# A change to a kernel

A Trainium2 kernel in Tile for eight cores. Each change is traced through the code before it is run; then its result is given, and at the end why.

## The inputs

From the reference program:

~~~python
D_MODEL = 2048
BATCH = 1
SEQ = 512
DEPTH = 2
CHUNK = 64
N_META = 16
D_A = D_MODEL // 2
CONV_WIDTH = 31
H_B = 8
DH_B = D_MODEL // (2 * H_B)
D_C = D_MODEL // 8
H_IDX = 16
D_IDX = 64
TOPK_MAX = 256
Q_BLOCK = 128
N_BUCKETS = 32
MAX_DISTANCE = 128
D_MIX_EVEN = D_A + H_B * DH_B
EVEN_SPLITS = (D_A, D_A, D_A, H_B * DH_B, D_C, H_B * DH_B, H_IDX * D_IDX, D_IDX, H_IDX)
P_EVEN = sum(EVEN_SPLITS)
H_C = 16
DK_C = D_MODEL // H_C
DV_C = D_MODEL // H_C
D_REC = H_C * DK_C
N_EVEN = (DEPTH + 1) // 2
N_ODD = DEPTH // 2
RMS_EPS = 1e-6
LN_EPS = 1e-5
NEG_INF = -1e30
kernel_name = 'chunk_causal_hybrid_conv_dsa_hgrn2'
_drawn_inputs = setup_float32
def setup_float32(seed: int = 0) -> dict:
    key = jax.random.key(0)
    ks = jax.random.split(key, 20)
    nrm = lambda k, shape, s: jax.random.normal(k, shape, jnp.float32) * s
    return {
        'x': nrm(ks[0], (BATCH, SEQ, D_MODEL), 1.0),
        'meta_tokens': nrm(ks[1], (N_META, D_MODEL), 1.0),
        'norm_gain': 1.0 + nrm(ks[2], (DEPTH, D_MODEL), 0.02),
        'final_norm_gain': 1.0 + nrm(ks[3], (D_MODEL,), 0.02),
        'rel_bias_table': nrm(ks[4], (N_BUCKETS, H_B), 0.5),
        'w_in_even': nrm(ks[5], (N_EVEN, D_MODEL, P_EVEN), D_MODEL ** -0.5),
        'conv_w': nrm(ks[6], (N_EVEN, CONV_WIDTH, D_A), CONV_WIDTH ** -0.5),
        'conv_b': nrm(ks[7], (N_EVEN, D_A), 0.01),
        'conv_ln_gain': 1.0 + nrm(ks[8], (N_EVEN, D_A), 0.02),
        'conv_ln_bias': nrm(ks[9], (N_EVEN, D_A), 0.01),
        'kv_norm_gain': 1.0 + nrm(ks[10], (N_EVEN, D_C), 0.02),
        'w_uk': nrm(ks[11], (N_EVEN, H_B, D_C, DH_B), D_C ** -0.5),
        'w_uv': nrm(ks[12], (N_EVEN, H_B, D_C, DH_B), D_C ** -0.5),
        'w_out_even': nrm(ks[13], (N_EVEN, D_MIX_EVEN, D_MODEL), D_MIX_EVEN ** -0.5),
        'w_in_odd': nrm(ks[14], (N_ODD, D_MODEL, 4 * D_REC), D_MODEL ** -0.5),
        'lb_logits': nrm(ks[15], (DEPTH, D_REC), 0.1),
        'rec_norm_gain': 1.0 + nrm(ks[16], (N_ODD, D_REC), 0.02),
        'w_out_odd': nrm(ks[17], (N_ODD, D_REC, D_MODEL), D_REC ** -0.5),
    }
def setup_float32(seed=0):
    import zlib
    import numpy as np
    out = dict(_drawn_inputs(seed))
    spreads = {}
    factors = {'norm_gain': 2.893,
     'final_norm_gain': 8.64,
     'conv_b': 8.0,
     'conv_ln_gain': 31.73,
     'conv_ln_bias': 58.231,
     'kv_norm_gain': 8.0,
     'lb_logits': 8.0,
     'rec_norm_gain': 25.773}
    for name, (base, spread) in spreads.items():
        noise = np.random.default_rng([zlib.crc32(name.encode()), seed]).standard_normal(out[name].shape)
        drawn = base * np.exp(spread * noise) if base else spread * noise
        out[name] = __import__('jax').numpy.asarray(drawn.astype(out[name].dtype))
    for name, factor in factors.items():
        out[name] = (out[name] * factor).astype(out[name].dtype)
    return out
def setup_inputs():
    return {k: jnp.asarray(v).astype(jnp.bfloat16) for k, v in setup_float32(0).items()}
~~~

## The kernel

This version passes the check below. Parts that the changes do not touch are left out, as marked.

~~~python
import math
import ml_dtypes
import numpy as np
import concourse.bass as bass
from concourse import mybir
BF = mybir.dt.bfloat16
F32 = mybir.dt.float32
ALU = mybir.AluOpType
ACT = mybir.ActivationFunctionType
AX = mybir.AxisListType
T = 528
D = 2048
NJ = 66
ALLAX = ("core_a", "core_b", "hbm")
NEG = -1.0e30
MARK = -3.0e38
VLEN = 656
HALF = ((0, 272), (272, 256))
def input_shard_spec():
    return {
        "conv_w": (None, None, ALLAX),
        "conv_b": (None, ALLAX),
# ... lines 23 to 31 left out
def _bucket(rel):
    nb, max_exact = 16, 8
    ret = np.where(rel > 0, nb, 0)
    n = np.abs(rel)
    nf = np.maximum(n, 1).astype(np.float32)
    large = max_exact + (
        np.log(nf / np.float32(max_exact)) / np.float32(math.log(128 / max_exact)) * np.float32(nb - max_exact)
    ).astype(np.int32)
    large = np.minimum(large, nb - 1)
    return ret + np.where(n < max_exact, n, large)
def _chunk(t):
    return np.where(t < 16, 0, 1 + (t - 16) // 64)
class _Consts:
    def __init__(self):
        self.cols = []
        self.at = {}
        self.n = 0
    def add(self, name, a):
        full = np.zeros((128, a.shape[1]), np.float32)
        full[: a.shape[0]] = a
        self.at[name] = (self.n, a.shape[0], a.shape[1])
        self.cols.append(full)
        self.n += a.shape[1]
    def array(self):
        return np.concatenate(self.cols, 1)
# ... lines 57 to 96 left out
def kernel(tc, ins, outs):
    nc = tc.nc
    G = [list(range(8))]
    pid = nc.partition_id()
    V, S, P, PE = nc.vector, nc.scalar, nc.gpsimd, nc.tensor
    dma = nc.sync.dma_start
# ... lines 103 to 106 left out
    vtab = nc.dram_tensor("vtab_own", [8, VLEN], BF)
    def dbg(name, ap, shape, dt):
        if not DBG:
            return
        d = nc.dram_tensor("dbg_" + name, shape, dt)
        dma(out=d[:], in_=ap)
# ... lines 113 to 117 left out
    def gather(cc_pool_dst, src, pat):
        with tc.collective(replica_groups=G, shared_outs=[cc_pool_dst], sems=1) as cc:
            inc = cc.remote_dma_broadcast_einops(cc_pool_dst, src, remote_sem=cc.sems[0], repeat=pat)
            cc.wait_inc(cc.sems[0], inc, acquire=[cc_pool_dst])
    def a2a(dst, src):
        with tc.collective(replica_groups=G, shared_outs=[dst], sems=1) as cc:
            inc = cc.remote_dma_broadcast_einops(dst, src, remote_sem=cc.sems[0], rearrange="R p S f -> S p R f")
            cc.wait_inc(cc.sems[0], inc, acquire=[dst])
    per = tc.sbuf_pool(name="per", bufs=1)
    per_p = per.__enter__()
    ar_cm = tc.sbuf_pool(name="arena", bufs=1)
    ar = ar_cm.__enter__()
    def A(name, shape, dt, off):
        return ar.tile(shape, dt, name=name, offset=off)
    psw_cm = tc.psum_pool(name="psw", bufs=2)
    psw = psw_cm.__enter__()
    pso_cm = tc.psum_pool(name="pso", bufs=4)
    pso = pso_cm.__enter__()
    def wide():
        return psw.tile([128, 2, 512], F32, name="wide", tag="wide")
    def one():
        return pso.tile([128, 512], F32, name="one", tag="one")
    def oneb():
        return pso.tile([128, 1024], BF, name="oneb", tag="one")
    cbt = per_p.tile([128, cb.n], BF, name="cbt")
    cft = per_p.tile([128, cf.n], F32, name="cft")
    def B(name, rows=None, lo=0, hi=None):
        o, r, n = cb.at[name]
        return cbt[: (rows or r), o + lo : o + (n if hi is None else hi)]
    def F(name, rows=None, lo=0, hi=None):
        o, r, n = cf.at[name]
        return cft[: (rows or r), o + lo : o + (n if hi is None else hi)]
    mh = per_p.tile([128, 8], F32, name="mh")
    pv = per_p.tile([128, 64], F32, name="pv")
    wout1 = per_p.tile([128, 16, 256], BF, name="wout1")
    win2 = [None] * 4
    h = per_p.tile([128, 2, T], F32, name="h")
    rh1 = per_p.tile([128, T], F32, name="rh1")
    rs1 = per_p.tile([128, 8], F32, name="rs1")
    hg = [per_p.tile([128, 2, n], BF, name=f"hg{i}") for i, (_, n) in enumerate(HALF)]
    def rstd_cols(ss, n, scale, eps, pool, nm, eng=None):
        v = pool.tile([128, 8], F32, name=nm + "_v")
        r = pool.tile([128, 8], F32, name=nm + "_r")
        (eng or V).tensor_scalar(v[:, :n], ss, scale, eps, ALU.mult, ALU.add)
        P.tensor_tensor(r[:, :n], v[:, :n], mh[:, :n], ALU.pow)
        return r
    def bcast(dsts, cols, m, pool, nm, cp=None):
        hl = pool.tile([128, m, 2], BF, name=f"{nm}_hl")
        V.tensor_copy(hl[:, :, 0], cols)
        V.tensor_tensor(hl[:, :, 1], cols, hl[:, :, 0], ALU.subtract)
        pt = oneb()
        PE.transpose(pt[: 2 * m, :128], hl[:].rearrange("p a b -> p (a b)"), B("id"))
        rw = pool.tile([2 * m, 128], BF, name=f"{nm}_rw")
        (cp or S.copy)(rw[:], pt[: 2 * m, :128])
        for j, o in enumerate(dsts):
            PE.matmul(o, B("pair", 2 * m, lo=j, hi=j + 1).to_broadcast([2 * m, 128]), rw[:, : o.shape[-1]], start=True, stop=True)
    man = tc.manual_schedule()
    man.__enter__()
    with tc.sbuf_pool(name="l0", bufs=1) as l0:
        warm = l0.tile([1, 8], F32, name="warm")
        sso = l0.tile([128, 8], F32, name="sso")
        ub = l0.tile([128, 30 + T], BF, name="ub")
# ... lines 180 to 184 left out
        dma(out=cbt[:, 0:266], in_=cb_dram[:, 0:266])
        prow0 = l0.tile([16, 128], BF, name="prow0")
        prow = l0.tile([36, 128], BF, name="prow")
        prow2 = l0.tile([10, 128], BF, name="prow2")
        NP = {"g0": 0}
# ... lines 190 to 193 left out
        def prm(name, ap, rows, eng=nc.gpsimd):
            NP[name] = 16 + cur[0]
            if cur[0] < 36:
                eng.dma_start(out=prow[cur[0] : cur[0] + rows], in_=ap)
            else:
                eng.dma_start(out=prow2[cur[0] - 36 : cur[0] - 36 + rows], in_=ap)
            cur[0] += rows
# ... lines 201 to 205 left out
        def pc(name, i=0):
            return pv[:, NP[name] + i : NP[name] + i + 1]
# ... lines 208 to 222 left out
        dma(out=mt[:], in_=meta[:, :])
        dma(out=wkw[:], in_=w1v[:, :, 6400:6480])
        dma(out=cft[:], in_=cf_dram[:])
        wm = A("wm", [128, 5, 16, 128], BF, 112256)
        def load_wm(si):
            base = (0, 1024, 3072, 4352, 2048)[si]
            dma(out=wm[:, si], in_=w1v[:, :, bass.ds(pid * 128 + base, 128)])
        load_wm(0)
        load_wm(1)
        prm("lb", ins["lb_logits"].rearrange("a (k p) -> (a k) p", p=128), 4, nc.sync)
        prm("rg", ins["rec_norm_gain"][0].rearrange("(k p) -> k p", p=128), 2, nc.sync)
        prm("gf", ins["final_norm_gain"].rearrange("(k p) -> k p", p=128), 2, nc.sync)
        prm("g1", g0[1].rearrange("(r k p) -> r k p", r=8, p=128)[bass.ds(pid, 1)].rearrange("a k p -> (a k) p"), 2, nc.sync)
        pp0 = oneb()
        PE.transpose(pp0[:, :16], prow0[:], B("id", 16, hi=16))
        V.tensor_copy(pv[:, :16], pp0[:, :16])
        pp = oneb()
        PE.transpose(pp[:, :36], prow[:], B("id", 36, hi=36))
        cwh = l0.tile([128, 31], F32, name="cwh")
        V.tensor_copy(pv[:, 16:52], pp[:, :36])
        V.tensor_scalar(cwh[:], pv[:, NP["cw"] : NP["cw"] + 31], 0.5, None, ALU.mult)
        xoT = l0.tile([128, 16, 66], BF, name="xoT")
        junk = A("junk", [128, D], BF, 24960)
# ... lines 246 to 253 left out
        def xtrans(n):
# ... lines 255 to 266 left out
            else:
# ... lines 268 to 270 left out
                V.tensor_copy(xT[:, :, 0:16], pt[:, :256].rearrange("p (a b) -> p a b", b=16))
        gb_ = pv[:, 0:16].unsqueeze(2)
        def hilo(src, n, nm, o1, o2):
            prod = A(nm + "_pr", [128, 16, n], F32, o1)
            hl = A(nm + "_hl", [128, 2, 16, n], BF, o2)
            gb = gb_.to_broadcast([128, 16, n])
            def hi(q):
                ks_ = slice(8 * q, 8 * q + 8)
                V.tensor_tensor(prod[:, ks_], src[:, ks_], gb[:, ks_], ALU.mult)
                S.copy(hl[:, 0, ks_], prod[:, ks_])
            def lo(q):
                ks_ = slice(8 * q, 8 * q + 8)
                V.tensor_tensor(hl[:, 1, ks_], prod[:, ks_], hl[:, 0, ks_], ALU.subtract)
            return hl, hi, lo
        rrall = l0.tile([128, 8], F32, name="rrall")
        dg = A("cdiag", [128, 31, 128], BF, 96128)
        def taps(lo, hi):
            for i in range(lo, hi):
                P.tensor_scalar(dg[:, i], B("id"), cwh[:, i : i + 1], 1.0, ALU.mult, ALU.mult)
# ... lines 290 to 292 left out
        xog = l0.tile([128, 16, 66], BF, name="xog")
# ... lines 294 to 306 left out
        def qi_mm(hl, k0, k1):
            for k in range(k0, k1):
                PE.matmul(pq[:], wqi_hl[:, hl, k], xT[:, k, 16:T], start=(hl == 0 and k == 0), stop=(hl == 1 and k == 15))
        xn = A("xn", [128, 16, T], BF, 79232)
        def norm(k0, k1):
            for k in range(k0, k1):
                V.tensor_scalar(xn[:, k], xT[:, k], pc("g0", k), None, ALU.mult)
# ... lines 314 to 324 left out
        S.copy(qsend[:, :, 0], pqv)
        V.tensor_tensor(qsend[:, :, 1], pqv, qsend[:, :, 0], ALU.subtract)
        pk = one()
        for k in range(16):
            PE.matmul(pk[:66, :160], xoT[:, k], wkw_hl[:, :, k], start=(k == 0), stop=(k == 15))
        def project(si, halves=(0, 1), o=None):
            o = o or wide()
            for half in halves:
                for k in range(16):
                    PE.matmul(
                        o[:, half, :264], wm[:, si, k], xn[:, k, 264 * half : 264 * half + 264], start=(k == 0), stop=(k == 15)
                    )
            return o
        def v2(ap):
            return ap.rearrange("p (a b) -> p a b", a=2)
        def scaled(dst, o):
            V.tensor_tensor(v2(dst), o[:, :, :264], v2(rh0[:]), ALU.mult)
        kw = l0.tile([66, 80], F32, name="kw")
        kw0 = l0.tile([66, 80], F32, name="kw0")
        kn = l0.tile([66, 64], F32, name="kn")
        khl = l0.tile([66, 2, 2, 64], BF, name="khl")
        kmine = l0.tile([128, 132], BF, name="kmine")
# ... lines 347 to 349 left out
        V.tensor_copy(khl[:, 0], kn[:].unsqueeze(1).to_broadcast([66, 2, 64]))
        V.tensor_tensor(khl[:, 1], kn[:].unsqueeze(1).to_broadcast([66, 2, 64]), khl[:, 0], ALU.subtract)
        wv = kw[:, 64:80].rearrange("p (a b) -> p a b", b=2)
        wev = l0.tile([66, 2, 8], F32, name="wev")
# ... lines 354 to 360 left out
        rh0 = l0.tile([128, T], F32, name="rh0")
        tv = l0.tile([128, T], F32, name="tv", tag="tf32", bufs=2)
        pgv = project(0, (0,))
        pr0 = wide()
        bcast([pr0[:, r // 4, 66 * (r % 4) : 66 * (r % 4) + 66] for r in range(8)], rrall[:], 8, l0, "rr0")
# ... lines 366 to 374 left out
        for a in range(2):
            PE.transpose(pkt[:, 66 * a : 66 * a + 66], khl[:, a].rearrange("p a b -> p (a b)"), B("id", 66, hi=66))
        project(0, (1,), pgv)
        V.tensor_copy(kmine[:], pkt[:, :132])
        kall = l0.tile([128, 8, 132], BF, name="kall")
        wsg = l0.tile([128, 8], F32, name="wsg")
        wab = l0.tile([128, 8], F32, name="wab")
# ... lines 382 to 389 left out
        P.tensor_copy(cbt[:, 266:267], kall[:, 0, 0:1])
        dma(out=cbt[:, 266:], in_=cb_dram[:, 266:])
        tab = l0.tile([32, 8], BF, name="tab")
        dma(out=tab[:], in_=ins["rel_bias_table"][:, :])
        wc = A("wc", [128, 16, 256], BF, 104064)
        dma(out=wc[:], in_=w1v[:, :, 4096:4352])
        load_wm(2)
        wuk = l0.tile([128, 2, 128], BF, name="wuk")
        dma(out=wuk[:], in_=ins["w_uk"][0][0].rearrange("(a p) d -> p a d", p=128))
        load_wm(3)
        load_wm(4)
        th = l0.tile([128, T], F32, name="th", tag="tf32", bufs=2)
        qrv = qrecv[:].rearrange("p a (b c) -> p a b c", c=64)
        V.tensor_copy(qbd[0:64, :, :, 0:64], qrv[0:64])
        V.tensor_copy(qbd[64:128, :, :, 64:128], qrv[64:128])
        scaled(tv[:], pgv)
        pgg = project(1)
        scaled(th[:], pgg)
        S.activation(th[:], th[:], ACT.Tanh, scale=0.5)
        V.scalar_tensor_tensor(ub[:, 30:], th[:], 1.0, tv[:], ALU.add, ALU.mult)
        kv = kall[:].rearrange("p r (a j) -> p r a j", a=2)
        acc = [A(f"acc{i}", [128, T], F32, 8192 + 2112 * i) for i in range(2)]
        for p in range(8):
# ... lines 413 to 419 left out
            rl = A(f"rl{p}", [128, T], F32, 12416 + 2112 * (p % 2))
            S.activation(v2(rl[:]), sp[:, :, :264], ACT.Relu, scale=wab[:, p : p + 1])
            if p == 0:
                V.tensor_scalar(acc[0][:], rl[:], wsg[:, 0:1], None, ALU.mult)
            else:
                V.scalar_tensor_tensor(acc[p % 2][:], rl[:], wsg[:, p : p + 1], acc[(p + 1) % 2][:], ALU.mult, ALU.add)
        pp2 = oneb()
        PE.transpose(pp2[:, :10], prow2[:], B("id", 10, hi=10))
        V.tensor_copy(pv[:, 52:62], pp2[:, :10])
        pb0, pb1 = one(), one()
        PE.matmul(pb0[:8, :512], tab[:], B("onehot", hi=512), start=True, stop=True)
        PE.matmul(pb1[:8, : VLEN - 512], tab[:], B("onehot", lo=512), start=True, stop=True)
        vt = l0.tile([8, VLEN], BF, name="vt")
        S.copy(vt[:, :512], pb0[:8, :512])
        S.copy(vt[:, 512:], pb1[:8, : VLEN - 512])
        dma(out=vtab[:, :], in_=vt[:])
        WB = [144 + 128 * b for b in range(4)]
        bst = [A(f"bst{b}", [128, WB[b] + 8], BF, 27200 + (0, 320, 896, 1728)[b]) for b in range(4)]
        bias = [l0.tile([128, WB[b]], BF, name=f"bias{b}") for b in range(4)]
        bstm = l0.tile([16, 24], BF, name="bstm")
        biasm = l0.tile([16, 16], BF, name="biasm")
        def vap(j0, nj, w):
            return bass.AP(vtab, 520 - 8 * j0, [[VLEN, 8], [-8, nj], [1, w]])
        for b in range(4):
            dma(out=bst[b][:, : WB[b] + 7], in_=vap(2 + 16 * b, 16, WB[b] + 7))
        dma(out=bstm[:, :23], in_=vap(0, 2, 23))
        wuv = l0.tile([128, 8, 2, 128], BF, name="wuv")
        for hh in range(8):
            dma(out=wuv[:, hh], in_=ins["w_uv"][0][hh].rearrange("(a p) d -> p a d", p=128))
        dma(out=wout1[:], in_=ins["w_out_even"][0].rearrange("(k p) n -> p k n", p=128))
        for si, off in ((1, 62336), (0, 70528), (2, 41856), (3, 50048)):
            win2[si] = A(f"win2{si}", [128, 16, 256], BF, off)
        def load_win(si):
            dma(out=win2[si][:], in_=wiv[:, :, bass.ds(pid * 256 + 2048 * si, 256)])
        sc = one()
        for half in range(2):
# ... lines 456 to 465 left out
        m8 = l0.tile([128, 128], F32, name="m8")
        def topk_rounds(lo, hi):
            for it in range(lo, hi):
                a = work[it % 2] if it else score
                b_ = work[(it + 1) % 2]
                V.max(out=m8[:, 8 * it : 8 * it + 8], in_=a[:])
                if it < 15:
                    V.match_replace(out=b_[:], in_to_replace=m8[:, 8 * it : 8 * it + 8], in_values=a[:], imm_value=MARK)
# ... lines 474 to 477 left out
        craw = l0.tile([66, 256], F32, name="craw")
        ssc = l0.tile([128, 8], F32, name="ssc")
        junk2 = l0.tile([66, 256], BF, name="junk2")
        P.memset(ssc[:], 1.0)
        S.activation(craw[:], pcl[:66, :256], ACT.Copy, scale=rso[:66, 0:1])
        S.activation(junk2[:, :256], craw[:], ACT.Square, accum_out=ssc[:66, 0:1])
        rsc = rstd_cols(ssc[:, 0:1], 1, 1.0 / 256, 1e-6, l0, "rsc", P)
        cn = l0.tile([66, 256], BF, name="cn")
        S.activation(cn[:], craw[:], ACT.Copy, scale=rsc[:66, 0:1])
        pcv = wide()
        def conv_half(half):
            for i in range(31):
                PE.matmul(pcv[:, half, :264], dg[:, i], ub[:, i + 264 * half : i + 264 * half + 264], start=(i == 0), stop=(i == 30))
        conv_half(0)
        pct = oneb()
        cmine = l0.tile([128, 132], BF, name="cmine")
        for a in range(2):
            PE.transpose(pct[:, 66 * a : 66 * a + 66], cn[:, 128 * a : 128 * a + 128], B("id", 66, hi=66))
        for a in range(2):
            S.activation(cmine[:, 66 * a : 66 * a + 66], pct[:, 66 * a : 66 * a + 66], ACT.Copy, scale=pc("kvg", a))
        call = l0.tile([128, 8, 132], BF, name="call")
        with tc.collective(replica_groups=G, shared_outs=[call[:]], sems=1) as cc:
            inc = cc.remote_dma_broadcast_einops(call[:], cmine[:], remote_sem=cc.sems[0], repeat="R p f -> S p R f")
            for b in range(4):
                P.tensor_copy(bias[b][:], bst[b][:, bass.ds(7 - pid, WB[b])])
            P.tensor_copy(biasm[:], bstm[:, bass.ds(7 - pid, 16)])
            cc.wait_inc(cc.sems[0], inc, acquire=[call[:]])
        P.tensor_copy(win2[1][:, 0, 0:1], call[:, 0, 0:1])
        load_win(1)
        cT = A("cT", [128, 2, T], BF, 8192)
        cv = call[:].rearrange("p r (a j) -> p a j r", a=2)
        for a in range(2):
            S.copy(cT[:, a].rearrange("p (j r) -> p j r", r=8), cv[:, a])
        conv_half(1)
        uc = l0.tile([128, T], BF, name="uc")
        uq = l0.tile([128, T], BF, name="uq")
        S.activation(v2(uc[:]), pcv[:, :, :264], ACT.Identity, bias=pc("cb"))
        S.activation(uq[:], uc[:], ACT.Square)
        pq_ = project(2, (0,))
        pst = one()
        stt = l0.tile([128, 10], F32, name="stt")
# ... lines 519 to 526 left out
        S.copy(stt[:16, 5:6], pst[:16, 5:6])
        sta = l0.tile([128, 8, 10], F32, name="sta")
        gather(sta[:], stt[:], "R p f -> S p R f")
        def norm_stats():
            sts = l0.tile([128, 10], F32, name="sts")
            V.tensor_reduce(sts[:], sta[:].rearrange("p r n -> p n r"), AX.X, ALU.add)
            V.tensor_scalar(sts[:], sts[:], 1.0 / 1024, None, ALU.mult)
            mu2 = l0.tile([128, 5], F32, name="mu2")
            V.tensor_tensor(mu2[:], sts[:, 0:5], sts[:, 0:5], ALU.mult)
            V.tensor_tensor(mu2[:], sts[:, 5:10], mu2[:], ALU.subtract)
            V.tensor_scalar(mu2[:], mu2[:], 0.0, None, ALU.max)
            return sts, rstd_cols(mu2[:], 5, 1.0, 1e-5, l0, "rln")
        lnx = l0.tile([128, T], F32, name="lnx", tag="tf32", bufs=2)
        lns = l0.tile([128, T], BF, name="lns")
        amine = l0.tile([128, T], BF, name="amine")
        aall = A("aall", [128, 8, T], BF, 96128)
        def norm_apply(sts, rln):
            rm = l0.tile([128, 10], F32, name="rm")
            V.tensor_copy(rm[:, 0:5], rln[:, :5])
            V.tensor_tensor(rm[:, 5:10], sts[:, 0:5], rln[:, :5], ALU.mult)
            pr2, pm2, p16 = one(), one(), one()
            dst = [p16[:, :16]] + [pr2[:, 128 * n : 128 * n + 128] for n in range(4)]
            dst += [p16[:, 16:32]] + [pm2[:, 128 * n : 128 * n + 128] for n in range(4)]
            bcast(dst, rm[:], 10, l0, "ln")
            for t0, n_, pa_, pb_ in ((16, 512, pr2[:], pm2[:]), (0, 16, p16[:, :16], p16[:, 16:32])):
                tsl = slice(t0, t0 + n_)
                V.tensor_tensor(lnx[:, tsl], uc[:, tsl], pa_, ALU.mult)
                V.tensor_tensor(lnx[:, tsl], lnx[:, tsl], pb_, ALU.subtract)
            V.tensor_scalar(lnx[:], lnx[:], pc("lng"), pc("lnb"), ALU.mult, ALU.add)
            S.activation(lns[:], lnx[:], ACT.Tanh, scale=0.5)
            V.scalar_tensor_tensor(lns[:], lns[:], 1.0, lnx[:], ALU.add, ALU.mult)
        def amine_():
            V.scalar_tensor_tensor(amine[:], lns[:], 0.25, ga[:], ALU.mult, ALU.mult)
        qT = l0.tile([128, T], BF, name="qT")
        project(2, (1,), pq_)
        scaled(qT[:], pq_)
        sw = one()
        PE.matmul(sw[:, :128], F("swap"), m8[:], start=True, stop=True)
        thr = l0.tile([128, 1], F32, name="thr")
        cand = l0.tile([128, 128], F32, name="cand")
        V.tensor_tensor(cand[:, 0:127], m8[:, 0:127], sw[:, 126::-1], ALU.min)
        V.tensor_tensor(cand[:, 127:128], m8[:, 127:128], sw[:, 127:128], ALU.max)
        V.tensor_reduce(thr[:], cand[:], AX.X, ALU.max)
        nm = l0.tile([128, 264], BF, name="nm")
        V.scalar_tensor_tensor(nm[:], score[:], thr[:], B("causal"), ALU.is_lt, ALU.max)
        nst = norm_stats()
        gsend = A("gsend", [128, 8, 2, 66], BF, 20864)
        puk = oneb()
        for a in range(2):
            PE.transpose(puk[:, 128 * a : 128 * a + 128], wuk[:, a], B("id"))
        wukT = l0.tile([128, 256], BF, name="wukT")
        S.activation(wukT[:], puk[:, :256], ACT.Copy, scale=128 ** -0.5)
        def to_send(dst, ps, fn):
            for half in range(2):
                S.activation(
                    dst[:, :, 33 * half : 33 * half + 33], ps[:, half, :264].rearrange("p (j r) -> p r j", r=8), fn
                )
        for a in range(2):
# ... lines 585 to 589 left out
            to_send(gsend[:, :, a], pl, ACT.Copy)
        qlat = A("qlat", [128, 8, 132], BF, 24032)
        a2a(qlat[:], gsend[:].rearrange("p a b c -> p a (b c)"))
        cs = A("cs", [128, 5, 256], BF, 10304)
        for n in range(5):
            rows = min(128, T - 128 * n)
            pt = oneb()
            for a in range(2):
                PE.transpose(pt[:rows, 128 * a : 128 * a + 128], cT[:, a, 128 * n : 128 * n + rows], B("id"))
            S.copy(cs[:rows, n], pt[:rows, :256])
        norm_apply(*nst)
        P.tensor_copy(win2[0][:, 0, 0:1], qlat[:, 0, 0:1])
        load_win(0)
        load_win(2)
        grv = qlat[:].rearrange("p h (a j) -> p h a j", a=2)
        qpk = A("qpk", [128, 2, 5, 128], BF, 38400)
        for a in range(2):
            V.tensor_copy(
                qpk[:, a, 0:4].rearrange("p b (h j) -> p b h j", h=8), grv[:, :, a, 2:66].rearrange("p h (b j) -> p b h j", b=4)
            )
            V.tensor_copy(qpk[:, a, 4, 0:16].rearrange("p (h j) -> p h j", h=8), grv[:, :, a, 0:2])
        oT = A("oT", [128, 2, 8, 66], BF, 58240)
        pend = {}
        def geom(b):
            return (16, 16, biasm) if b < 0 else (128, WB[b], bias[b])
        def att_qk(b, bank):
            rows, W, bs = geom(b)
            pieces = [(0, W)] if W <= 512 else [(0, 264), (264, 264)]
            for i, (s0, w) in enumerate(pieces):
                o = bank[:rows, i, :w]
                for a in range(2):
                    PE.matmul(o, qpk[:, a, b if b >= 0 else 4, :rows], cT[:, a, s0 : s0 + w], start=(a == 0), stop=False)
                PE.matmul(o, B("id", rows, hi=rows), bs[:rows, s0 : s0 + w], start=False, stop=(b < 0))
            pend[b] = (bank, pieces)
        def att_mask(b):
# ... lines 625 to 637 left out
            mx = l0.tile([128, 1], F32, name="mx", bufs=3)
            V.tensor_reduce(mx[:rows], lv, AX.XY, ALU.max, negate=True)
            pr = l0.tile([128, W], BF, name=f"pr{b}")
            sm = l0.tile([128, 1], F32, name="sm", bufs=5)
# ... lines 642 to 645 left out
        def att_scale(b):
            rows, W, pr, sm = pend[b]
            rr = l0.tile([128, 1], F32, name="rr", bufs=2)
            V.reciprocal(rr[:rows], sm[:rows])
            V.tensor_scalar(pr[:rows, :W], pr[:rows, :W], rr[:rows], None, ALU.mult)
        def att_t(b):
            rows, W, pr, sm = pend[b]
            ns = (W + 127) // 128
            pt = oneb()
            for n in range(ns):
                w = min(128, W - 128 * n)
                PE.transpose(pt[:w, 128 * n : 128 * n + rows], pr[:rows, 128 * n : 128 * n + w], B("id", rows, hi=rows))
            pT = l0.tile([128, 5, 128], BF, name="pT", bufs=5)
            if ns > 1:
                S.copy(pT[:, : ns - 1, :rows], pt[:, : 128 * (ns - 1)].rearrange("p (a b) -> p a b", b=128)[:, :, :rows])
            V.tensor_copy(pT[:16, ns - 1, :rows], pt[:16, 128 * (ns - 1) : 128 * (ns - 1) + rows])
            pend[b] = (rows, W, ns, pT)
# ... lines 663 to 680 left out
        JH = ((0, 34), (34, 32))
        ball = [A(f"ball{i}", [128, 8, 8 * nj], BF, (104576, 83456)[i]) for i, (_, nj) in enumerate(JH)]
        bmine = [l0.tile([128, 8, nj], BF, name=f"bmine{i}") for i, (_, nj) in enumerate(JH)]
        def att_out(i):
            j0, nj = JH[i]
            pbo = one()
            for hh in range(8):
                for a in range(2):
                    PE.matmul(
                        pbo[:, nj * hh : nj * hh + nj], wuv[:, hh, a], oT[:, a, hh, j0 : j0 + nj], start=(a == 0), stop=(a == 1)
                    )
            V.scalar_tensor_tensor(
                bmine[i][:], pbo[:, : 8 * nj].rearrange("p (h j) -> p h j", h=8), 0.5, gbr[:, :, j0 : j0 + nj], ALU.mult, ALU.mult
            )
        def att_send(i):
            gather(ball[i][:], bmine[i][:].rearrange("p a b -> p (a b)"), "R p f -> S p R f")
        ga = l0.tile([128, T], BF, name="ga")
        tga = l0.tile([128, T], BF, name="tga")
        gate_o = [None]
        def gate_a():
            gate_o[0] = project(4)
        def gate_post():
            gaz = l0.tile([128, T], F32, name="gaz", tag="tf32", bufs=2)
            scaled(gaz[:], gate_o[0])
            S.activation(tga[:], gaz[:], ACT.Tanh, scale=0.5)
            V.scalar_tensor_tensor(ga[:], tga[:], 1.0, gaz[:], ALU.add, ALU.mult)
        gate_a()
        gate_post()
        amine_()
        lbd = per_p.tile([128, 2], F32, name="lbd")
        V.tensor_tensor(lbd[:], pv[:, NP["lb"] : NP["lb"] + 2], pv[:, NP["lb"] + 2 : NP["lb"] + 4], ALU.subtract)
        lbt = per_p.tile([128, 2], F32, name="lbt")
        S.activation(lbt[:], lbd[:], ACT.Tanh, scale=0.5)
        fsc = per_p.tile([128, 2], F32, name="fsc")
        fbi = per_p.tile([128, 2], F32, name="fbi")
        fmn = per_p.tile([128, 2], F32, name="fmn")
        V.tensor_scalar(fsc[:], lbt[:], 0.25, 0.25, ALU.mult, ALU.add)
        V.tensor_scalar(fbi[:], fsc[:], -1.0, 1.0, ALU.mult, ALU.add)
        V.tensor_scalar(fmn[:], fsc[:], 1.0, 2.4e-7, ALU.mult, ALU.add)
        V.tensor_tensor(fbi[:], fbi[:], fmn[:], ALU.max)
        bw0, bw1 = wide(), wide()
        b1, b2 = one(), one()
        att_qk(-1, bw0[:, 1:2])
# ... lines 724 to 732 left out
        gbz = l0.tile([128, T], F32, name="gbz", tag="tf32", bufs=2)
        gbt = l0.tile([128, T], BF, name="gbt")
        gbs = A("gbs", [128, 8, 66], BF, 22976)
        pgb = project(3)
        scaled(gbz[:], pgb)
        S.activation(gbt[:], gbz[:], ACT.Tanh, scale=0.5)
        V.scalar_tensor_tensor(
            gbs[:],
# ... lines 741 to 743 left out
            ALU.add,
            ALU.mult,
        )
        for b in (-1, 0, 1, 2, 3):
            att_scale(b)
        gbr = A("gbr", [128, 8, 66], BF, 26144)
        with tc.collective(replica_groups=G, shared_outs=[gbr[:], aall[:]], sems=2) as cc:
            i0 = cc.remote_dma_broadcast_einops(aall[:], amine[:], remote_sem=cc.sems[0], repeat="R p f -> S p R f")
            i1 = cc.remote_dma_broadcast_einops(gbr[:], gbs[:], remote_sem=cc.sems[1], rearrange="R p S f -> S p R f")
            cc.wait_inc(cc.sems[1], i1, acquire=[gbr[:]])
            cc.wait_inc(cc.sems[0], i0, acquire=[aall[:]])
        P.tensor_copy(win2[3][:, 0, 0:1], gbr[:, 0, 0:1])
        load_win(3)
        wout2 = A("wout2", [128, 16, 256], BF, 30208)
        for b in (-1, 0, 1, 2, 3):
# ... lines 759 to 769 left out
        NST = (3, 2)
        hsa = [per_p.tile([128, 8, NST[i]], F32, name=f"hsa{i}") for i in range(2)]
        hst = [per_p.tile([128, NST[i]], F32, name=f"hst{i}") for i in range(2)]
        V.memset(hst[0][:], 0.0)
        pys = [None, None]
        def y_mm(i, part):
# ... lines 776 to 780 left out
            for a in range(2):
                cs_ = slice(128 * a, 128 * a + 128)
                for k in range(8):
                    if part == 0:
                        PE.matmul(py[:, a, :n], wout1[:, k, cs_], aall[:, k, t0 : t0 + n], start=(k == 0), stop=False)
                    else:
                        PE.matmul(py[:, a, :n], wout1[:, 8 + k, cs_], bv[:, k], start=False, stop=(k == 7))
        def y_post(i):
            t0, n = HALF[i]
            for a in range(2):
                V.tensor_tensor(h[:, a, t0 : t0 + n], pys[i][:, a, :n], h[:, a, t0 : t0 + n], ALU.add)
                S.activation(hg[i][:, a], h[:, a, t0 : t0 + n], ACT.Copy, scale=pc("g1", a))
            for a in range(2):
                S.activation(hsum[:, a, t0 : t0 + n], h[:, a, t0 : t0 + n], ACT.Square)
        def y_stats(i):
            pss = one()
            for q, (c0, w) in enumerate(((0, 16), (16, 128), (144, 128)) if i == 0 else ((272, 128), (400, 128))):
                for a in range(2):
                    PE.matmul(pss[:w, q : q + 1], hsum[:, a, c0 : c0 + w], B("ones", hi=1), start=(a == 0), stop=(a == 1))
            if i == 0:
                V.tensor_copy(hst[0][:16, 0:1], pss[:16, 0:1])
                V.tensor_copy(hst[0][:, 1:3], pss[:, 1:3])
            else:
                V.tensor_copy(hst[1][:], pss[:, 0:2])
        def y_send(i, between):
            with tc.collective(replica_groups=G, shared_outs=[hallp[i][:], hsa[i][:]], sems=2) as cc:
                i1 = cc.remote_dma_broadcast_einops(hallp[i][:], hg[i][:], remote_sem=cc.sems[1], repeat="R p a f -> S p R a f")
                between()
                i0 = cc.remote_dma_broadcast_einops(hsa[i][:], hst[i][:], remote_sem=cc.sems[0], repeat="R p f -> S p R f")
                cc.wait_inc(cc.sems[1], i1, acquire=[hallp[i][:]])
                cc.wait_inc(cc.sems[0], i0, acquire=[hsa[i][:]])
        def y_rstd(i):
            c0 = (0, 3)[i]
            n = NST[i]
            hsr = per_p.tile([128, n], F32, name=f"hsr{i}")
            V.tensor_reduce(hsr[:], hsa[i][:].rearrange("p r n -> p n r"), AX.X, ALU.add)
            hsv = per_p.tile([128, n], F32, name=f"hsv{i}")
            V.tensor_scalar(hsv[:], hsr[:], 1.0 / D, 1e-6, ALU.mult, ALU.add)
            P.tensor_tensor(rs1[:, c0 : c0 + n], hsv[:], mh[:, :n], ALU.pow)
# ... lines 820 to 822 left out
        def mid0():
            y_mm(1, 0)
            y_stats(0)
# ... lines 826 to 829 left out
    with tc.sbuf_pool(name="l1", bufs=1) as l1:
        LT = (272, 256)
        X0 = (16, 0)
        CH = ((1, 2), (3, 4))
        N = 256
# ... lines 835 to 841 left out
        sq2 = [A("sq20", [128, 2, 256], BF, 40448), l1.tile([128, 2, 256], BF, name="sq21")]
        osend = [l1.tile([128, 2, 256], BF, name=f"osend{i}") for i in range(2)]
        oall = [A(f"oall{i}", [128, 8, 512], BF, 8192 * i) for i in range(2)]
        falls = [A("fall0", [128, 8, 512], BF, 16384), A("fall1", [128, 8, 512], BF, 62336)]
        PIECE = {n: 1024 * j for j, n in enumerate(("qin", "kst", "xl64", "xl32", "xl16", "ql", "kl", "ks"))}
        def pt_(nm, i):
            return A(f"{nm}{i}", [128, 2, N], BF, 79232 + 8192 * i + PIECE[nm])
        def b_(i):
            return bcs[i][:, :, 16:272] if i == 0 else bcs[i][:, :, 1:257]
        def prev_(i):
            lo = 15 if i == 0 else 0
            return bcs[i][:, :, lo : lo + 256].rearrange("p h (c l) -> p h c l", l=128)[:, :, :, 0:1]
        def k_(i):
            return kks[i][:, :, X0[i] : X0[i] + N]
        def q_(i):
            return qqs[i][:, :, X0[i] : X0[i] + N]
        def seg(i, si, hd, o):
            n = LT[i]
            for k in range(16):
                PE.matmul(
                    o[:, hd], win2[si][:, k, 128 * hd : 128 * hd + 128], hallp[i][:, k // 2, k % 2], start=(k == 0), stop=(k == 15)
                )
        def seg_tile(i):
            return wide()[:, :, : LT[i]]
        def rows(i):
# ... lines 867 to 874 left out
            if i == 0:
                S.activation(rh1[:, 0:16], pa[:, 256:272], ACT.Copy, scale=0.5)
                t0 = 16
            S.activation(rh1[:, t0 : t0 + 256], pa[:, 0:256], ACT.Copy, scale=0.5)
        def scale_tokens(i, o):
            t0, n = HALF[i]
            z = l1.tile([128, 2, n], F32, name=f"z{i}", tag="z", bufs=4)
            V.tensor_tensor(z[:], o, rh1[:, t0 : t0 + n].unsqueeze(1).to_broadcast([128, 2, n]), ALU.mult)
            return z
        def tanh_of(i, z):
            th_ = l1.tile([128, 2, LT[i]], BF, name=f"th{i}", tag="th", bufs=3)
            S.activation(th_[:], z[:], ACT.Tanh)
            return th_
        def silu_q(i, z, th_):
            V.scalar_tensor_tensor(qqs[i][:], th_[:], 1.0, z[:], ALU.add, ALU.mult)
        def silu_g(i, z, th_):
            V.scalar_tensor_tensor(ggs[i][:], th_[:], 1.0, z[:], ALU.add, ALU.mult)
        def forget(i, z):
            n = LT[i]
            S.activation(z[:], z[:], ACT.Tanh)
            for hd in range(2):
                V.tensor_scalar(z[:, hd], z[:, hd], fsc[:, hd : hd + 1], fbi[:, hd : hd + 1], ALU.mult, ALU.add)
            P.tensor_scalar(kks[i][:], z[:], -1.0, 1.0, ALU.mult, ALU.add)
            lf = l1.tile([128, 2, n], F32, name=f"lf{i}")
            S.activation(lf[:], z[:], ACT.Ln)
            return lf
        def running(i, lf):
            if i == 1:
                V.tensor_copy(bcs[1][:, :, 0:1], bcs[0][:, :, 271:272])
            for hd in range(2):
                o = bcs[i][:, hd] if i == 0 else bcs[i][:, hd, 1:257]
                V.tensor_tensor_scan(
                    o, lf[:, hd], lf[:, hd], 0.0 if i == 0 else bcs[1][:, hd, 0:1], ALU.add, ALU.bypass
                )
        def seg_v(c):
            i = 0 if c < 3 else 1
            rows_, c0 = (16, 0) if c == 0 else (128, (0, 16, 144, 0, 128)[c])
            pvv = one()
            for k in range(16):
                PE.matmul(
                    pvv[:rows_, :256], hallp[i][:, k // 2, k % 2, c0 : c0 + rows_], win2[2][:, k], start=(k == 0), stop=(k == 15)
                )
            S.activation(vvs[c][:rows_], pvv[:rows_, :256], ACT.Copy, scale=rs1[:rows_, c : c + 1])
        fac = [dict(), dict()]
        def dtile(i):
            return l1.tile([128, 2, N], F32, name=f"dl{i}", tag="dl", bufs=4)
        def etile(i, nm):
            return l1.tile([128, 2, N], BF, name=f"{nm}{i}", tag="e", bufs=7)
        def level_exp(i, L, eng):
            d = dtile(i)
            bl = b_(i).rearrange("p h (n l) -> p h n l", l=2 * L)
            ref = bl[:, :, :, L - 1 : L].to_broadcast([128, 2, N // (2 * L), L])
            dv = d[:].rearrange("p h (n l) -> p h n l", l=2 * L)
            eng.tensor_tensor(dv[:, :, :, :L], ref, bl[:, :, :, :L], ALU.subtract)
            eng.tensor_tensor(dv[:, :, :, L:], bl[:, :, :, L:], ref, ALU.subtract)
            e = etile(i, "el")
            S.activation(e[:], d[:], ACT.Exp)
            fac[i][L] = e
        def level_mul(i, L):
            e = fac[i][L]
            xl = pt_(f"xl{L}", i)
            ev, xv, kv_, qv_ = (t.rearrange("p h (n l) -> p h n l", l=2 * L) for t in (e[:], xl[:], k_(i), q_(i)))
            V.tensor_tensor(xv[:, :, :, :L], ev[:, :, :, :L], kv_[:, :, :, :L], ALU.mult)
            V.tensor_tensor(xv[:, :, :, L:], ev[:, :, :, L:], qv_[:, :, :, L:], ALU.mult)
            fac[i][L] = (xl, xl)
        def leaf_exp(i):
            d = dtile(i)
            bl = b_(i).rearrange("p h (n l) -> p h n l", l=16)
            V.tensor_tensor(
                d[:].rearrange("p h (n l) -> p h n l", l=16),
                bl,
                bl[:, :, :, 7:8].to_broadcast([128, 2, N // 16, 16]),
                ALU.subtract,
            )
            V.tensor_scalar(d[:], d[:], 40.0, -40.0, ALU.min, ALU.max)
            e1, e2 = etile(i, "e1"), etile(i, "e2")
            S.activation(e1[:], d[:], ACT.Exp)
            S.activation(e2[:], d[:], ACT.Exp, scale=-1.0)
            fac[i]["e"] = (e1, e2)
        def leaf_mul(i):
            e1, e2 = fac[i]["e"]
            ql, kl = pt_("ql", i), pt_("kl", i)
            V.tensor_tensor(ql[:], q_(i), e1[:], ALU.mult)
            V.tensor_tensor(kl[:], k_(i), e2[:], ALU.mult)
            fac[i]["leaf"] = (kl, ql)
        def carry_exp(i, eng):
# ... lines 961 to 978 left out
            dd_ = l1.tile([128, 2, 2], F32, name=f"dd_{i}")
            eng.tensor_tensor(dd_[:].unsqueeze(3)[:, :, :nk], last[:, :, :nk], prev_(i)[:, :, :nk], ALU.subtract)
            dec = l1.tile([128, 2, 2], F32, name=f"dec{i}")
            S.activation(dec[:, :, :nk], dd_[:, :, :nk], ACT.Exp)
            fac[i]["eq"], fac[i]["ek"], fac[i]["dec"] = eq, ek, dec
            if i == 0:
                dm = l1.tile([128, 2, 16], F32, name="dm")
                eng.tensor_tensor(dm[:], bcs[0][:, :, 15:16].to_broadcast([128, 2, 16]), bcs[0][:, :, 0:16], ALU.subtract)
                em = l1.tile([128, 2, 16], BF, name="em")
                S.activation(em[:], dm[:], ACT.Exp)
                fac[0]["em"] = em
        def carry_mul(i):
            qin = pt_("qin", i)
            V.tensor_tensor(qin[:], q_(i), fac[i]["eq"][:], ALU.mult)
            fac[i]["qin"] = qin
        kmt = l1.tile([128, 2, 16], BF, name="km")
        kms = l1.tile([16, 256], BF, name="kms")
        def keys_mul(i):
            n = (256, 128)[i]
            kst = pt_("kst", i)
            V.tensor_tensor(kst[:, :, :n], k_(i)[:, :, :n], fac[i]["ek"][:, :, :n], ALU.mult)
            if i == 0:
                V.tensor_tensor(kmt[:], kks[0][:, :, 0:16], fac[0]["em"][:], ALU.mult)
            fac[i]["kst"] = kst
# ... lines 1003 to 1020 left out
        def states(i):
# ... lines 1022 to 1035 left out
            for c in cs_:
                new = l1.tile([128, 256], F32, name="state", bufs=2)
# ... lines 1038 to 1046 left out
                s_b = l1.tile([128, 256], BF, name=f"s_b{c}")
# ... lines 1048 to 1050 left out
        LV = (("lv64", 64), ("lv32", 32), ("lv16", 16), ("leaf", "leaf"))
        ams = [dict(), dict()]
        def scores(i):
            for nm_, key in LV:
# ... lines 1055 to 1061 left out
                am = l1.tile([128, 512], BF, name=f"am_{nm_}")
# ... lines 1063 to 1070 left out
        def values(i):
            pos[i] = po, pss_ = one(), one()
            for hd in range(2):
# ... lines 1074 to 1080 left out
                o2 = l1.tile([128, 256], BF, name="o2", bufs=2)
# ... lines 1082 to 1090 left out
        def rms(i, between=lambda: None):
            po, pss_ = pos[i]
            rv = l1.tile([128, 4], F32, name=f"rv{i}")
            ro = l1.tile([128, 4], F32, name=f"ro{i}")
            V.tensor_scalar(rv[:], pss_[:, :4], 1.0 / 128, 1e-6, ALU.mult, ALU.add)
            P.tensor_tensor(ro[:], rv[:], mh[:, :4], ALU.pow)
            on = l1.tile([128, 2, 256], F32, name="on")
# ... lines 1098 to 1111 left out
        st4 = [l1.tile([128, 2], F32, name=f"st4{i}") for i in range(2)]
        st4a = [l1.tile([128, 8, 2], F32, name=f"st4a{i}") for i in range(2)]
        fins = [l1.tile([128, 2, 256], BF, name=f"fin{i}") for i in range(2)]
        def y2(i, parts=(0, 1)):
            ov = oall[i][:].rearrange("p r (a t) -> p r a t", a=2)
            t0 = 16 + 256 * i
            for a in parts:
                py = one()
                for k in range(16):
                    PE.matmul(
                        py[:, :256], wout2[:, k, 128 * a : 128 * a + 128], ov[:, k // 2, k % 2], start=(k == 0), stop=(k == 15)
                    )
                V.tensor_tensor(h2s[i][:, a], py[:, :256], h[:, a, t0 : t0 + 256], ALU.add)
                S.activation(zfs[i][:, a], h2s[i][:, a], ACT.Copy, scale=pc("gf", a))
                S.activation(sq2[i][:, a], h2s[i][:, a], ACT.Square)
# ... lines 1127 to 1141 left out
        def o_send(cc, sem, i):
            return cc.remote_dma_broadcast_einops(
                oall[i][:], osend[i][:].rearrange("p a b -> p (a b)"), remote_sem=sem, repeat="R p f -> S p R f"
            )
        def fin_send(cc, sems, i):
            return (
                cc.remote_dma_broadcast_einops(st4a[i][:], st4[i][:], remote_sem=sems[0], repeat="R p f -> S p R f"),
                cc.remote_dma_broadcast_einops(
                    falls[i][:], fins[i][:].rearrange("p a b -> p (a b)"), remote_sem=sems[1], repeat="R p f -> S p R f"
                ),
            )
        def final(i):
            s4 = l1.tile([128, 2], F32, name=f"s4{i}")
            V.tensor_reduce(s4[:], st4a[i][:].rearrange("p r n -> p n r"), AX.X, ALU.add)
            rsf = rstd_cols(s4[:], 2, 1.0 / D, 1e-6, l1, f"rsf{i}")
            for q in range(2):
                f = falls[i][:, :, 256 * q : 256 * q + 256]
                V.tensor_scalar(f, f, rsf[:, q : q + 1], None, ALU.mult)
                dma(out=outv[2 * i + q], in_=f)
        of = seg_tile(0)
# ... lines 1162 to 1171 left out
        dma(out=wout2[:], in_=ins["w_out_odd"][0].rearrange("(k p) n -> p k n", p=128))
# ... lines 1173 to 1259 left out
DBG = False
~~~

## The check

Each version is built for the chip and then run in the instruction-level simulator with its race detector on. The run must end, and the outputs must be finite and agree with the reference within bounds. A version can fail by a data race, a semaphore race, a deadlock, NaN or inf, wrong values, a read of memory that it has not written, or a refusal by the build. The simulator fills memory that was never written with NaN and refuses most reads of bytes that still belong to an earlier tile. Tile gives a tile its slot at its first write; tiles of one tag take their slots in the order in which the code first writes them, while other ready work may be reordered; a deadlock over slots is found when the kernel is built.

## Change 1, to the kernel above

~~~diff
--- before.py
+++ after.py
@@ -426,12 +426,26 @@
         pp2 = oneb()
         PE.transpose(pp2[:, :10], prow2[:], B("id", 10, hi=10))
         V.tensor_copy(pv[:, 52:62], pp2[:, :10])
+        lbd = per_p.tile([128, 2], F32, name="lbd")
+        V.tensor_tensor(lbd[:], pv[:, NP["lb"] : NP["lb"] + 2], pv[:, NP["lb"] + 2 : NP["lb"] + 4], ALU.subtract)
+        lbt = per_p.tile([128, 2], F32, name="lbt")
+        S.activation(lbt[:], lbd[:], ACT.Tanh, scale=0.5)
+        fsc = per_p.tile([128, 2], F32, name="fsc")
+        fbi = per_p.tile([128, 2], F32, name="fbi")
+        fmn = per_p.tile([128, 2], F32, name="fmn")
+        V.tensor_scalar(fsc[:], lbt[:], 0.25, 0.25, ALU.mult, ALU.add)
+        V.tensor_scalar(fbi[:], fsc[:], -1.0, 1.0, ALU.mult, ALU.add)
+        V.tensor_scalar(fmn[:], fsc[:], 1.0, 2.4e-7, ALU.mult, ALU.add)
+        V.tensor_tensor(fbi[:], fbi[:], fmn[:], ALU.max)
         pb0, pb1 = one(), one()
         PE.matmul(pb0[:8, :512], tab[:], B("onehot", hi=512), start=True, stop=True)
         PE.matmul(pb1[:8, : VLEN - 512], tab[:], B("onehot", lo=512), start=True, stop=True)
         vt = l0.tile([8, VLEN], BF, name="vt")
         S.copy(vt[:, :512], pb0[:8, :512])
         S.copy(vt[:, 512:], pb1[:8, : VLEN - 512])
+        wuv = l0.tile([128, 8, 2, 128], BF, name="wuv")
+        for hh in range(8):
+            dma(out=wuv[:, hh], in_=ins["w_uv"][0][hh].rearrange("(a p) d -> p a d", p=128))
         dma(out=vtab[:, :], in_=vt[:])
         WB = [144 + 128 * b for b in range(4)]
         bst = [A(f"bst{b}", [128, WB[b] + 8], BF, 27200 + (0, 320, 896, 1728)[b]) for b in range(4)]
@@ -443,10 +457,6 @@
         for b in range(4):
             dma(out=bst[b][:, : WB[b] + 7], in_=vap(2 + 16 * b, 16, WB[b] + 7))
         dma(out=bstm[:, :23], in_=vap(0, 2, 23))
-        wuv = l0.tile([128, 8, 2, 128], BF, name="wuv")
-        for hh in range(8):
-            dma(out=wuv[:, hh], in_=ins["w_uv"][0][hh].rearrange("(a p) d -> p a d", p=128))
-        dma(out=wout1[:], in_=ins["w_out_even"][0].rearrange("(k p) n -> p k n", p=128))
         for si, off in ((1, 62336), (0, 70528), (2, 41856), (3, 50048)):
             win2[si] = A(f"win2{si}", [128, 16, 256], BF, off)
         def load_win(si):
@@ -502,8 +512,8 @@
                 P.tensor_copy(bias[b][:], bst[b][:, bass.ds(7 - pid, WB[b])])
             P.tensor_copy(biasm[:], bstm[:, bass.ds(7 - pid, 16)])
             cc.wait_inc(cc.sems[0], inc, acquire=[call[:]])
-        P.tensor_copy(win2[1][:, 0, 0:1], call[:, 0, 0:1])
-        load_win(1)
+        P.tensor_copy(wout1[:, 0, 0:1], call[:, 0, 0:1])
+        dma(out=wout1[:], in_=ins["w_out_even"][0].rearrange("(k p) n -> p k n", p=128))
         cT = A("cT", [128, 2, T], BF, 8192)
         cv = call[:].rearrange("p r (a j) -> p a j r", a=2)
         for a in range(2):
@@ -527,6 +537,8 @@
         S.copy(stt[:16, 5:6], pst[:16, 5:6])
         sta = l0.tile([128, 8, 10], F32, name="sta")
         gather(sta[:], stt[:], "R p f -> S p R f")
+        P.tensor_copy(win2[1][:, 0, 0:1], sta[:, 0, 0:1])
+        load_win(1)
         def norm_stats():
             sts = l0.tile([128, 10], F32, name="sts")
             V.tensor_reduce(sts[:], sta[:].rearrange("p r n -> p n r"), AX.X, ALU.add)
@@ -597,10 +609,19 @@
             for a in range(2):
                 PE.transpose(pt[:rows, 128 * a : 128 * a + 128], cT[:, a, 128 * n : 128 * n + rows], B("id"))
             S.copy(cs[:rows, n], pt[:rows, :256])
-        norm_apply(*nst)
-        P.tensor_copy(win2[0][:, 0, 0:1], qlat[:, 0, 0:1])
-        load_win(0)
-        load_win(2)
+        ga = l0.tile([128, T], BF, name="ga")
+        tga = l0.tile([128, T], BF, name="tga")
+        gate_o = [None]
+        def gate_a():
+            gaz = l0.tile([128, T], F32, name="gaz", tag="tf32", bufs=2)
+            o = project(4)
+            gate_o[0] = gaz
+            return lambda: scaled(gaz[:], o)
+        def gate_post():
+            gaz = gate_o[0]
+            S.activation(tga[:], gaz[:], ACT.Tanh, scale=0.5)
+            V.scalar_tensor_tensor(ga[:], tga[:], 1.0, gaz[:], ALU.add, ALU.mult)
+        gate_ev = gate_a()
         grv = qlat[:].rearrange("p h (a j) -> p h a j", a=2)
         qpk = A("qpk", [128, 2, 5, 128], BF, 38400)
         for a in range(2):
@@ -608,6 +629,11 @@
                 qpk[:, a, 0:4].rearrange("p b (h j) -> p b h j", h=8), grv[:, :, a, 2:66].rearrange("p h (b j) -> p b h j", b=4)
             )
             V.tensor_copy(qpk[:, a, 4, 0:16].rearrange("p (h j) -> p h j", h=8), grv[:, :, a, 0:2])
+        gate_ev()
+        norm_apply(*nst)
+        P.tensor_copy(win2[0][:, 0, 0:1], qlat[:, 0, 0:1])
+        load_win(0)
+        load_win(2)
         oT = A("oT", [128, 2, 8, 66], BF, 58240)
         pend = {}
         def geom(b):
@@ -694,30 +720,6 @@
             )
         def att_send(i):
             gather(ball[i][:], bmine[i][:].rearrange("p a b -> p (a b)"), "R p f -> S p R f")
-        ga = l0.tile([128, T], BF, name="ga")
-        tga = l0.tile([128, T], BF, name="tga")
-        gate_o = [None]
-        def gate_a():
-            gate_o[0] = project(4)
-        def gate_post():
-            gaz = l0.tile([128, T], F32, name="gaz", tag="tf32", bufs=2)
-            scaled(gaz[:], gate_o[0])
-            S.activation(tga[:], gaz[:], ACT.Tanh, scale=0.5)
-            V.scalar_tensor_tensor(ga[:], tga[:], 1.0, gaz[:], ALU.add, ALU.mult)
-        gate_a()
-        gate_post()
-        amine_()
-        lbd = per_p.tile([128, 2], F32, name="lbd")
-        V.tensor_tensor(lbd[:], pv[:, NP["lb"] : NP["lb"] + 2], pv[:, NP["lb"] + 2 : NP["lb"] + 4], ALU.subtract)
-        lbt = per_p.tile([128, 2], F32, name="lbt")
-        S.activation(lbt[:], lbd[:], ACT.Tanh, scale=0.5)
-        fsc = per_p.tile([128, 2], F32, name="fsc")
-        fbi = per_p.tile([128, 2], F32, name="fbi")
-        fmn = per_p.tile([128, 2], F32, name="fmn")
-        V.tensor_scalar(fsc[:], lbt[:], 0.25, 0.25, ALU.mult, ALU.add)
-        V.tensor_scalar(fbi[:], fsc[:], -1.0, 1.0, ALU.mult, ALU.add)
-        V.tensor_scalar(fmn[:], fsc[:], 1.0, 2.4e-7, ALU.mult, ALU.add)
-        V.tensor_tensor(fbi[:], fbi[:], fmn[:], ALU.max)
         bw0, bw1 = wide(), wide()
         b1, b2 = one(), one()
         att_qk(-1, bw0[:, 1:2])
@@ -734,6 +736,10 @@
         gbt = l0.tile([128, T], BF, name="gbt")
         gbs = A("gbs", [128, 8, 66], BF, 22976)
         pgb = project(3)
+        gate_post()
+        for b in (-1, 0, 1, 2, 3):
+            att_scale(b)
+        amine_()
         scaled(gbz[:], pgb)
         S.activation(gbt[:], gbz[:], ACT.Tanh, scale=0.5)
         V.scalar_tensor_tensor(
@@ -744,8 +750,6 @@
             ALU.add,
             ALU.mult,
         )
-        for b in (-1, 0, 1, 2, 3):
-            att_scale(b)
         gbr = A("gbr", [128, 8, 66], BF, 26144)
         with tc.collective(replica_groups=G, shared_outs=[gbr[:], aall[:]], sems=2) as cc:
             i0 = cc.remote_dma_broadcast_einops(aall[:], amine[:], remote_sem=cc.sems[0], repeat="R p f -> S p R f")
~~~

### Trace

1. Hunks in order.
- (a) `lbd…fbi` moves up, after `V.tensor_copy(pv[:, 52:62], ...)`. It touches `per_p` tiles and `pv`.
- (b) `wuv` and its eight DMAs move before the `vtab` write.
- (c) The `wout1` DMA leaves its old place.
- (d) After the `call` collective, a Pool marker and DMA into `wout1` replace those for `win2[1]`.
- (e) The `win2[1]` marker and load follow the `sta` gather.
- (f) `gate_a` splits into `project(4)` and a deferred `scaled`. It runs before `qpk`; `gate_ev()`, `norm_apply`, `load_win(0)` and `load_win(2)` follow `qpk`. It touches tags "wide" and "tf32".
- (g) The old gate and lb block is removed.
- (h) `gate_post`, `att_scale` and `amine_` sit between `project(3)` and `scaled(gbz[:], pgb)`.

2. Hunk (a): does `pv` hold lb yet? The lb, rg, gf and g1 rows number 4+2+2+2 = 10, which matches `prow2` with 10 rows and columns 52:62. The copy into 52:62 is the V instruction written just above `lbd`, and the read is an ordinary tracked dependence. `S.activation(lbt...)` reads `lbd`, then V reads `lbt`. Every operand is F32 SBUF, and the names are unique. The old block is deleted, so nothing is written twice. `forget` reads `fsc` and `fbi` much later. Closed.

3. Hunk (b): the eight `wuv` slices are written from an input, and `att_out` reads them later. `dma(out=vtab[:, :], ...)` still precedes every `vap` read, so the DRAM order is unchanged. Closed.

4. Hunks (c) and (d): who writes `wout1` before `y_mm`? The marker writes one BF column from `call[:, 0, 0:1]`, also BF, after `wait_inc(... acquire=[call[:]])`. The full DMA then overwrites all 16×256 columns. Marker and DMA touch the same tile, so Tile orders the two writes. GpSimd sees SBUF only, which is legal. `y_mm` comes after both in program order.

5. Hunk (e): `sta` is F32 and `win2[1]` is BF, so the marker is a casting Pool copy in SBUF. `sta` is acquired inside `gather`, and `norm_stats` reads the whole of it anyway. `win2[1]` occupies 62336 to 70528. Could a tile sit there between the old and new places? Such a tile would already have overlapped the live `win2[1]`. The printed tile in between, `cT` (8192 to 10304), is clear. Its consumer `seg` is in the later pool. Closed.

6. Hunk (f), tag "tf32", bufs=2. First writes used to run `tv`, `th`, `lnx`, `gaz`, `gbz`; now they run `tv`, `th`, `gaz`, `lnx`, `gbz`. `gaz` takes `tv`'s slot, whose last reader is the `ub` instruction. `lnx` takes `th`'s slot, released by the same instruction. `gbz` needs one of these two slots: is `gaz` read after `gbz` is written? `gate_post()` stands before `scaled(gbz[:], pgb)`, so both readers of `gaz` are earlier. The `lnx` tile() call precedes that of `gaz`, but the slot goes by first write. No cycle.

7. Tag "wide", bufs=2. The gate's tile is filled by PE, then held while V waits for `qlat` at the `qpk` copies. The a2a for `qlat` needs `gsend`, produced earlier, so V's wait does not depend on this bank being freed. `gate_ev()` drains it before `bw0` and `bw1`. `norm_apply` takes only "one" tiles: three plus the `bcast` `oneb`, four of four, with earlier `cs` tiles drained by `S.copy`. Their order is unchanged. `project(4)` reads `wm[:, 4]` at 128640 to 132736 and `xn` up to 96128; the later `aall` ends at 104576 and touches neither.

8. `load_win(0)` (70528 to 78720) and `load_win(2)` (41856 to 50048) now follow `qpk`, which ends at 38400+2560 = 40960. No overlap.

9. Hunk (h): `amine_` reads `lns` from `norm_apply` and `ga` from `gate_post`; both are earlier, and `amine` precedes the `aall` send. `att_scale` needs `pend` and `sm`; att_mask is partly left out, but the calls still come after the left-out lines 724 to 732 and before the transposes. Could holding `pgb` through `att_scale` block? Its V work waits on S exponentials written earlier, not on PE, and `scaled(gbz...)` then frees the bank. `rr` keeps its order.

10. No printed line shows a fault. The riskiest access is `gbz` reusing a slot of tag "tf32", closed by `norm_apply` and `gate_post()` standing ahead of `scaled(gbz[:], pgb)`. The arithmetic is unchanged, so a pass is forecast, with the left-out attention lines as the remaining uncertainty.

Verdict before the run: it passes the check (chance of passing: 88 in 100).

### Result

The version passed the check.

## Why change 1 passed

A near version deadlocked:

~~~text
concourse.bass_interp.DeadlockException: Deadlock detected!
Tile wide_1064 (needed by I-1079, InstMatmult from kernel.py::644) is waiting for a slot of tag 'wide' (without tag= or offset=, a tile's tag is its name) of pool 'psw' (bufs=2); all of that tag's slots are held by wide_1063, wide_987.
If the tiles on a line above must be live at the same time, raise bufs= for their tag or give some of them another tag.
Core 0, ins I-1080, InstMatmult from kernel.py::644 deadlocked waiting for instruction I-1079, InstMatmult from kernel.py::644 to start in instruction I-1080
[cut]
~~~

From that version to this one:

~~~diff
--- before.py
+++ after.py
@@ -614,11 +614,13 @@
         gate_o = [None]
         def gate_a():
-            gate_o[0] = project(4)
+            gaz = l0.tile([128, T], F32, name="gaz", tag="tf32", bufs=2)
+            o = project(4)
+            gate_o[0] = gaz
+            return lambda: scaled(gaz[:], o)
         def gate_post():
-            gaz = l0.tile([128, T], F32, name="gaz", tag="tf32", bufs=2)
-            scaled(gaz[:], gate_o[0])
+            gaz = gate_o[0]
             S.activation(tga[:], gaz[:], ACT.Tanh, scale=0.5)
             V.scalar_tensor_tensor(ga[:], tga[:], 1.0, gaz[:], ALU.add, ALU.mult)
-        gate_a()
+        gate_ev = gate_a()
         grv = qlat[:].rearrange("p h (a j) -> p h a j", a=2)
         qpk = A("qpk", [128, 2, 5, 128], BF, 38400)
@@ -628,4 +630,5 @@
             )
             V.tensor_copy(qpk[:, a, 4, 0:16].rearrange("p (h j) -> p h j", h=8), grv[:, :, a, 0:2])
+        gate_ev()
         norm_apply(*nst)
         P.tensor_copy(win2[0][:, 0, 0:1], qlat[:, 0, 0:1])
~~~

The place most likely to break was the two slots of tag `wide`. The moved gate projection fills one through `project(4)`, and the attention code then asks for `bw0, bw1 = wide(), wide()`, with `pgb = project(3)` after them.

In the passing version `gate_ev()` runs `scaled(gaz[:], o)` right after the `qpk` copies. That is the last read of the gate's PSUM tile, so its slot is free before `bw0` and `bw1` are first written.

In the near version `scaled(gaz[:], gate_o[0])` still stood inside `gate_post`. The first hunk takes it out, and `gate_ev()` in the second puts it early. With the read left in `gate_post`, which this change calls only after `pgb = project(3)`, the gate's tile stays held while `bw0` and `bw1` need both slots. The message fits: `wide_1064` waits while `wide_1063` and `wide_987` hold tag `wide` with `bufs=2`. The message gives no source names, but line 644 of the near version, counted from the diffs, is the `qpk` matmul in `att_qk`, and the consecutive numbers 1063 and 1064 fit `bw0, bw1 = wide(), wide()`. That leaves `wide_987` as the gate's tile, whose last reader is still to come. The code order and the message decide the case: in a manual schedule, a slot's last reader must not have to wait for work that stands behind a later request that needs that slot.

On a chip. No chip run of this version is shown, and a pass in the simulator leaves that open.

The trace in hindsight. The forecast was right. Step 7 decided it: `gate_ev()` "drains it before `bw0` and `bw1`", the very line the near version lacked. Step 6 is right that `gaz` is read by `gate_post()` before `gbz` is written.

Step 5's overlap argument holds for tiles in left-out lines too, because the starting version passes with `win2[1]` live from its old place; only the look at `cT` is limited to printed tiles. Step 9 rested on left-out lines: `att_mask` and what stands between `att_qk(-1, ...)` and `gbz`. The pass settles that doubt for this simulator run. Step 10 called the reuse of a slot of tag "tf32" by `gbz` the riskiest access, while the near version broke on tag `wide`, which step 7 had treated.

To carry over. When a projection into a two-slot PSUM tag is moved earlier, check that its last reader also moves ahead of the later requests that need both slots, even if the rest of its post-processing stays late.
